# A change to a kernel

A Trainium2 kernel in Tile. Each change is traced through the code before it is run; then its result is given, and at the end why.

## The inputs

From the reference program:

~~~python
D_MODEL = 1024
BATCH = 1
SEQ = 1024
DEPTH = 1
CHUNK = 64
LEFT_CHUNKS = 8
BAND = (LEFT_CHUNKS + 1) * CHUNK
ATT_HEAD_DIM = 64
ATT_HEADS = D_MODEL // 128
ATT_WIDTH = ATT_HEADS * ATT_HEAD_DIM
REL_CLIP = 128
CONV_CH = D_MODEL // 4
CONV_K = 3
SG_WIDTH = D_MODEL // 4
SG_GROUPS = 4
SG_GROUP_DIM = SG_WIDTH // SG_GROUPS
SG_BLOCK = 128
GROUP_DIM = 64
MIX_WIDTH = ATT_WIDTH + CONV_CH + SG_WIDTH
N_GROUPS = MIX_WIDTH // GROUP_DIM
IN_WIDTH = 3 * ATT_WIDTH + 3 * CONV_CH + 2 * SG_WIDTH
D_FF = 4 * D_MODEL
EPS = 1e-6
kernel_name = "hybrid_chunk_attn_gconv_gmlp_trunk"
_first_inputs = setup_inputs
_narrow_inputs = setup_inputs
_drawn_inputs = setup_inputs
def setup_inputs(seed: int = 0) -> dict:
    key = jax.random.key(seed)
    ks = jax.random.split(key, 16)
    f32 = jnp.float32
    nrm = lambda k, shp, sc: jax.random.normal(k, shp, f32) * sc
    return {
        "x": nrm(ks[0], (BATCH, SEQ, D_MODEL), 1.0),
        "mix_norm_g": 1.0 + nrm(ks[1], (DEPTH, D_MODEL), 0.02),
        "w_in": nrm(ks[2], (DEPTH, D_MODEL, IN_WIDTH), D_MODEL ** -0.5),
        "rel_bias": nrm(ks[3], (DEPTH, ATT_HEADS, 2 * REL_CLIP + 1), 0.1),
        "conv_w": nrm(ks[4], (DEPTH, CONV_K, CONV_CH), CONV_K ** -0.5),
        "sg_ln_g": 1.0 + nrm(ks[5], (DEPTH, SG_WIDTH), 0.02),
        "sg_ln_b": nrm(ks[6], (DEPTH, SG_WIDTH), 0.02),
        "sg_w": nrm(ks[7], (DEPTH, SG_GROUPS, SG_BLOCK, SG_BLOCK), 0.5 * SG_BLOCK ** -0.5),
        "sg_b": 1.0 + nrm(ks[8], (DEPTH, SG_GROUPS, SG_BLOCK), 0.02),
        "group_norm_g": 1.0 + nrm(ks[9], (DEPTH, MIX_WIDTH), 0.02),
        "w_out": nrm(ks[10], (DEPTH, MIX_WIDTH, D_MODEL), 0.5 * MIX_WIDTH ** -0.5),
        "mlp_norm_g": 1.0 + nrm(ks[11], (DEPTH, D_MODEL), 0.02),
        "w_up": nrm(ks[12], (DEPTH, D_MODEL, D_FF), D_MODEL ** -0.5),
        "w_down": nrm(ks[13], (DEPTH, D_FF, D_MODEL), 0.5 * D_FF ** -0.5),
        "final_norm_g": 1.0 + nrm(ks[14], (D_MODEL,), 0.02),
    }
def setup_inputs(seed=0):
    import zlib
    import numpy as np
    out = dict(_first_inputs(seed))
    spreads = {}
    factors = {'mix_norm_g': 3.411,
     'sg_ln_g': 8.0,
     'sg_ln_b': 8.0,
     'sg_b': 8.0,
     'group_norm_g': 6.056,
     'mlp_norm_g': 5.096,
     'final_norm_g': 2.876}
    for name, (base, spread) in spreads.items():
        noise = np.random.default_rng([zlib.crc32(name.encode()), seed]).standard_normal(out[name].shape)
        drawn = base * np.exp(spread * noise) if base else spread * noise
        out[name] = __import__('jax').numpy.asarray(drawn.astype(out[name].dtype))
    for name, factor in factors.items():
        out[name] = (out[name] * factor).astype(out[name].dtype)
    return out
def setup_inputs(seed=0):
    out = dict(_narrow_inputs(seed))
    wider = {'sg_ln_g': 12.0, 'sg_ln_b': 12.0, 'sg_b': 12.0, 'final_norm_g': 3.25}
    for name, times in wider.items():
        mean = out[name].mean()
        out[name] = (mean + times * (out[name] - mean)).astype(out[name].dtype)
    return out
def setup_inputs(seed=0):
    import zlib
    import numpy as np
    out = dict(_drawn_inputs(seed))
    spreads = {}
    factors = {}
    for name, (base, spread) in spreads.items():
        noise = np.random.default_rng([zlib.crc32(name.encode()), seed]).standard_normal(out[name].shape)
        drawn = base * np.exp(spread * noise) if base else spread * noise
        out[name] = __import__('jax').numpy.asarray(drawn.astype(out[name].dtype))
    for name, factor in factors.items():
        out[name] = (out[name] * factor).astype(out[name].dtype)
    return out
~~~

## The kernel

This version passes the check below.

~~~python
from contextlib import ExitStack
import concourse.bass as bass
import concourse.tile as tile
from concourse import mybir
from concourse._compat import with_exitstack
from concourse.masks import make_identity
F32 = mybir.dt.float32
F32R = mybir.dt.float32r
AF = mybir.ActivationFunctionType
ALU = mybir.AluOpType
AX = mybir.AxisListType
PSUM = bass.MemoryType.PSUM
P = 128
T = 1024
D = 1024
NT = T // P
NK = D // P
HD = 64
NH = 8
CLIP = 128
EPS = 1e-6
NEG = -1e30
HALF = 512
C_V, C_BG, C_CG, C_XH, C_SU = 1024, 1536, 1792, 2048, 2304
NF = 4096 // P
TUNE = {"rate": [[2] * 16, [2] * 16, [2] * 16, [3] * 16], "a": 1, "pool": 0, "defer": 1, "drain": 1}
@with_exitstack
def trunk(ctx, tc, x, mix_g, w_in, rb_rev, conv_w, sg_ln_g, sg_ln_b, sg_w, sg_b,
          gn_g, w_out, mlp_g, w_up, w_down, fin_g, out):
    nc = tc.nc
    V, A, G, PE = nc.vector, nc.scalar, nc.gpsimd, nc.tensor
    load = nc.sync.dma_start
    const = ctx.enter_context(tc.tile_pool(name="const", bufs=1))
    W = ctx.enter_context(tc.tile_pool(name="W", bufs=2))
    L = ctx.enter_context(tc.tile_pool(name="L", bufs=1))
    sm = ctx.enter_context(tc.tile_pool(name="sm", bufs=8))
    SLOTS = {"N": 16, "QK": 6, "QC": 2, "VY": 10}
    def big(tag, shape, dt, name):
        return L.tile(shape, dt, tag=tag, bufs=SLOTS[tag], name=name)
    def raw_tile(shape, name):
        return W.tile(shape, F32, tag="wr", bufs=3, name=name)
    def split(raw, hi, lo):
        A.activation(hi, raw, AF.Copy)
        V.tensor_tensor(lo, raw, hi.bitcast(F32), op=ALU.subtract)
    def split_bg(raw, hi, lo):
        A.activation(hi, raw, AF.Copy)
        (G if TUNE["pool"] else V).tensor_tensor(lo, raw, hi.bitcast(F32), op=ALU.subtract)
    def load_w(src, name, raw=None, split=split):
        if raw is None:
            raw = raw_tile([P, NK, P], f"wr_{name}")
        load(raw, src.rearrange("(k p) m -> p k m", p=P))
        hi = W.tile([P, NK, P], F32R, tag="wh", name=f"wh_{name}")
        lo = W.tile([P, NK, P], F32R, tag="wl", name=f"wl_{name}")
        split(raw, hi, lo)
        return hi, lo
    def mm3(ps, sh, sl, mh, ml, start, stop):
        PE.matmul(ps, lhsT=sh, rhs=mh, start=start, stop=False)
        PE.matmul(ps, lhsT=sh, rhs=ml, start=False, stop=False)
        PE.matmul(ps, lhsT=sl, rhs=mh, start=False, stop=stop)
    ident = const.tile([P, P], F32, name="ident")
    make_identity(nc, ident)
    eps_t = const.tile([P, 1], F32, name="eps_t")
    G.memset(eps_t, EPS)
    mhalf = const.tile([P, 16], F32, name="mhalf")
    G.memset(mhalf, -0.5)
    cols = const.tile([P, 20], F32, name="cols")
    gneg = const.tile([P, 8], F32, name="gneg")
    ones = const.tile([P, P], F32R, name="ones")
    dram = ctx.enter_context(tc.tile_pool(name="dram", bufs=1, space=bass.MemoryType.DRAM))
    toep = dram.tile([NH, P, 384], F32, name="toep")
    def rstd_of(ss, n, scale):
        ms = sm.tile([P, 16], F32, tag="ms", name="ms")
        V.tensor_scalar(ms[:, :n], ss, scale, EPS, op0=ALU.mult, op1=ALU.add)
        r = sm.tile([P, 16], F32, tag="rs", name="rs")
        G.tensor_tensor(r[:, :n], ms[:, :n], mhalf[:, :n], op=ALU.pow)
        return r[:, :n]
    def rms_rows(src, g_bc, dst):
        ss = sm.tile([P, 1], F32, tag="ss", name="ss")
        A.activation(dst, src, AF.Square, accum_out=ss)
        r = rstd_of(ss, 1, 1.0 / D)
        V.scalar_tensor_tensor(dst, src, r, g_bc, op0=ALU.mult, op1=ALU.mult)
    class Rows:
        def __init__(self, name, tags):
            self.name = name
            self.tags = tags
            self.h = {}
            self.l = {}
        def alloc(self, hf, kp):
            if (hf, kp) not in self.h:
                tag = self.tags(hf, kp)
                self.h[hf, kp] = big(tag, [P, 2, HALF], F32R, f"{self.name}h{hf}{kp}")
                self.l[hf, kp] = big(tag, [P, 2, HALF], F32R, f"{self.name}l{hf}{kp}")
        def put(self, hf, kp, sl, ps):
            h, l = self.h[hf, kp], self.l[hf, kp]
            A.activation(h[:, :, sl], ps, AF.Copy)
            V.tensor_tensor(l[:, :, sl], ps, h.bitcast(F32)[:, :, sl], op=ALU.subtract)
        def hi(self, hf, k):
            return self.h[hf, k // 2][:, k % 2, :]
        def lo(self, hf, k):
            return self.l[hf, k // 2][:, k % 2, :]
    mixed = Rows("mx", lambda hf, kp: "QK" if kp == 3 or (hf, kp) == (0, 0) else "N")
    attn = ExitStack()
    AP_ = attn.enter_context(tc.tile_pool(name="att", bufs=2))
    psA = attn.enter_context(tc.tile_pool(name="psA", bufs=2, space=PSUM, reuse_waits="tile"))
    ring = {"tags": ["acc"], "i": 0}
    def acc_tile(name, tag=None):
        if tag is None:
            ring["i"] += 1
            tag = ring["tags"][ring["i"] % len(ring["tags"])]
        return psA.tile([P, 1024 if tag == "S" else HALF], F32, tag=tag, bufs=2,
                        name=name)[:, :HALF]
    def tmp(name, dt=F32, m=HALF):
        return AP_.tile([P, HALF], dt, tag="tmp", bufs=4, name=name)[:, :m]
    def wide(name):
        return psA.tile([P, 1024], F32, tag="S", bufs=2, name=name)
    n = Rows("n", lambda hf, kp: "N")
    v2 = {}
    gmix = big("VY", [P, D], F32, "gmix")
    def load_moving(c0, m, name, place):
        kk = 1024 // m
        out_ = []
        for j in range(NK // kk):
            raw = raw_tile([P, kk, m], f"wr_{name}{j}")
            load(raw, w_in[j * kk * P:(j + 1) * kk * P, c0:c0 + m].rearrange("(k p) m -> p k m", p=P))
            hi, lo = place(j, kk, m)
            split(raw, hi, lo)
            out_ += [(hi[:, i, :], lo[:, i, :]) for i in range(kk)]
        return out_
    def place_w(name):
        return lambda j, kk, m: (W.tile([P, kk, m], F32R, tag="wh", name=f"{name}h{j}"),
                                 W.tile([P, kk, m], F32R, tag="wl", name=f"{name}l{j}"))
    def place_v(j, kk, m):
        if j == 3:
            return place_w("wv")(j, kk, m)
        return [big("QK", [P, kk, m], F32R, f"wv{a}{j}") for a in "hl"]
    def token_proj(t, ws, m, name):
        hf, sl = t // 4, slice((t % 4) * P, (t % 4 + 1) * P)
        ps = acc_tile(name)[:, :m]
        for k in range(NK):
            mm3(ps, n.hi(hf, k)[:, sl], n.lo(hf, k)[:, sl], ws[k][0], ws[k][1],
                k == 0, k == NK - 1)
        return ps
    ring["tags"] = ["acc", "PT", "acc"]
    vf = []
    for t in range(NT):
        hf, sl = t // 4, slice((t % 4) * P, (t % 4 + 1) * P)
        for kp in range(4):
            n.alloc(hf, kp)
        xt = raw_tile([P, D], f"x{t}")
        load(xt, x[t * P:(t + 1) * P, :])
        if t == 0:
            load(gmix, mix_g.partition_broadcast(P))
        xn = big("VY", [P, D], F32, f"xn{t}")
        rms_rows(xt, gmix, xn)
        ps = wide(f"xT{t}").rearrange("p (k m) -> p k m", k=NK)
        for k in range(NK):
            PE.transpose(ps[:, k, :], xn[:, k * P:(k + 1) * P], ident)
        for kp in range(4):
            n.put(hf, kp, sl, ps[:, 2 * kp:2 * kp + 2, :])
        if t == 0:
            wv = load_moving(C_V, 512, "wv", place_v)
            vf = [big("VY", [P, NT, P], F32, f"vf{p}") for p in range(4)]
        ps = token_proj(t, wv, 512, f"v{t}")
        for p in range(4):
            A.activation(vf[p][:, t, :], ps[:, p * P:(p + 1) * P], AF.Copy)
    def expand_v(p):
        v4 = vf[p].rearrange("p t (h e) -> p t h e", h=2)
        for hf in range(2):
            v2[p, hf] = big("VY", [P, 4, 2, P], F32R, f"v2{p}{hf}")
            for j in range(2):
                src = v4[:, 4 * hf:4 * hf + 4, j]
                dst = v2[p, hf][:, :, j]
                A.activation(dst[:, :, 0:HD], src, AF.Copy)
                V.tensor_tensor(dst[:, :, HD:P], src, dst.bitcast(F32)[:, :, 0:HD], op=ALU.subtract)
    rows = tmp("rows", m=P)
    load(rows[0:8, :], gn_g.rearrange("(c p) -> c p", p=P))
    load(rows[8:14, :], conv_w.rearrange("j (c p) -> (j c) p", p=P))
    load(rows[14:18, :], sg_b)
    ps = acc_tile("colsT")
    PE.transpose(ps[:, 0:18], rows[0:18, :], ident[0:18, 0:18])
    V.tensor_copy(cols[:, 0:18], ps[:, 0:18])
    V.tensor_scalar(gneg, ps[:, 0:8], -0.5, None, op0=ALU.mult)
    gcol = cols[:, 0:8]
    tmpc = tmp("tmpc", m=P)
    G.memset(tmpc, 0.0)
    G.memset(tmpc[0:64, 0:64], 1.0 / HD)
    G.memset(tmpc[64:128, 64:128], 1.0 / HD)
    V.tensor_copy(ones, tmpc)
    sel = tmp("sel8", m=P)
    G.memset(sel, 1.0)
    for j in range(2):
        v = sel[0:8, j * HD:(j + 1) * HD]
        G.affine_select(out=v, in_=v, pattern=[[0, HD]], compare_op=ALU.is_ge, fill=0.0,
                        base=-4 * j, channel_multiplier=1)
        G.affine_select(out=v, in_=v, pattern=[[0, HD]], compare_op=ALU.is_ge, fill=0.0,
                        base=4 * j + 3, channel_multiplier=-1)
    sel8 = AP_.tile([8, P], F32R, tag="sel8", bufs=1, name="sel8")
    V.tensor_copy(sel8, sel[0:8, :])
    mask8 = AP_.tile([8, 4], F32, tag="mask8", bufs=1, name="mask8")
    V.tensor_tensor(mask8, ident[0:8, 0:4], ident[0:8, 4:8], op=ALU.add)
    tmpd = tmp("tmpd", m=P)
    G.memset(tmpd, 0.0)
    G.memset(tmpd[0:1, 64:128], 1.0)
    crow = AP_.tile([P, P], F32R, tag="crow", bufs=1, name="crow")
    V.tensor_copy(crow, tmpd)
    tmpe = tmp("tmpe", m=64)
    G.memset(tmpe, NEG)
    cneg = AP_.tile([P, 64], F32R, tag="cneg", bufs=1, name="cneg")
    V.tensor_copy(cneg, tmpe)
    for h2 in range(4):
        rbt = raw_tile([P, 2, 257], f"rbt{h2}")
        load(rbt, rb_rev[2 * h2:2 * h2 + 2, :].partition_broadcast(P))
        vt = big("VY", [P, 2, 384], F32, f"vt{h2}")
        G.memset(vt, 0.0)
        for j in range(2):
            V.tensor_scalar(vt[:, j, 127:384], rbt[:, j, :], rbt[:, j, 0:1], None, op0=ALU.subtract)
        load(toep[2 * h2:2 * h2 + 2].rearrange("h p i -> p h i"), vt)
    def bias_tile(h):
        b = AP_.tile([P, 256], F32, tag="bias", name=f"bias{h}")
        flat = toep[h].rearrange("p i -> (p i)")
        load(b, flat[127:127 + P * 383].rearrange("(p i) -> p i", i=383)[:, 0:256])
        G.memset(b[0:64, 192:256], NEG)
        return b
    def chan_proj(hf, w, name):
        ps = acc_tile(name)
        for k in range(NK):
            mm3(ps, w[0][:, k, :], w[1][:, k, :], n.hi(hf, k), n.lo(hf, k), k == 0, k == NK - 1)
            yield
        return ps
    fillq = []
    def fill(cnt):
        while cnt > 0 and fillq:
            try:
                next(fillq[0])
                cnt -= 1
            except StopIteration:
                fillq.pop(0)
    def drain():
        fill(1 << 30)
    def qk_proj(p, res):
        for nm, c0, sc in (("k", 512, 1.0), ("q", 0, 0.125)):
            c = big("QC", [P, T], F32, f"{nm}c{p}")
            w = load_w(w_in[:, c0 + p * P:c0 + (p + 1) * P], f"{nm}{p}",
                       raw=c.rearrange("p (k m) -> p k m", k=NK), split=split_bg if p else split)
            for hf in range(2):
                ps = yield from chan_proj(hf, w, f"{nm}{p}{hf}")
                A.activation(c[:, hf * HALF:(hf + 1) * HALF], ps, AF.Copy, scale=sc)
            res.append(c)
    def expand(p, j, kc, qc):
        a, b = slice(j * HD, (j + 1) * HD), slice((1 - j) * HD, (2 - j) * HD)
        kh = big("QK", [P, T], F32R, f"kh{p}{j}")
        kl = big("QK", [P, T], F32R, f"kl{p}{j}")
        q2 = big("QK", [P, T], F32R, f"q{p}{j}")
        A.activation(kh[a, :], kc[a, :], AF.Copy)
        load(kh.bitcast(F32)[b, :], kh.bitcast(F32)[a, :])
        V.tensor_tensor(kl[a, :], kc[a, :], kh.bitcast(F32)[a, :], op=ALU.subtract)
        load(kl.bitcast(F32)[b, :], kl.bitcast(F32)[a, :])
        A.activation(q2[a, :], qc[a, :], AF.Copy)
        V.tensor_tensor(q2[b, :], qc[a, :], q2.bitcast(F32)[a, :], op=ALU.subtract)
        return q2, kh, kl
    def group_norm(y, c, nm, lsum=None):
        ps = acc_tile(f"ms{nm}")
        if lsum is not None:
            l2 = sm.tile([P, 8], F32, tag="l2", bufs=2, name=f"l2{nm}")
            V.scalar_tensor_tensor(l2, lsum, EPS, lsum, op0=ALU.mult, op1=ALU.mult)
            pt = psA.tile([P, HALF], F32, tag="PT", bufs=2, name=f"lT{nm}")
            PE.transpose(pt[0:8, 0:P], l2, ident)
            l3 = tmp(f"l3{nm}")[0:8]
            V.tensor_tensor(l3.rearrange("p (a m) -> p a m", m=P),
                            pt[0:8, 0:P].unsqueeze(1).to_broadcast([8, 4, P]),
                            mask8.unsqueeze(2).to_broadcast([8, 4, P]), op=ALU.mult)
            lh, ll = tmp(f"lh{nm}", F32R)[0:8], tmp(f"ll{nm}", F32R)[0:8]
            split(l3, lh, ll)
            yield
            PE.matmul(ps, lhsT=sel8, rhs=lh, start=True, stop=False)
            PE.matmul(ps, lhsT=sel8, rhs=ll, start=False, stop=False)
        sqh = tmp(f"sqh{nm}", F32R)
        A.activation(sqh, y, AF.Square)
        sq = tmp(f"sq{nm}")
        A.activation(sq, y, AF.Square)
        sql = tmp(f"sql{nm}", F32R)
        V.tensor_tensor(sql, sq, sqh.bitcast(F32), op=ALU.subtract)
        yield
        PE.matmul(ps, lhsT=ones, rhs=sqh, start=lsum is None, stop=False)
        PE.matmul(ps, lhsT=ones, rhs=sql, start=False, stop=True)
        eps = EPS if lsum is None else 0.0
        y0 = tmp(f"y0{nm}")
        A.activation(y0, ps, AF.Ln, bias=eps_t if lsum is None else 0.0)
        A.activation(y0, y0, AF.Exp, scale=-0.5)
        yield
        a = tmp(f"ra{nm}")
        A.activation(a, y0, AF.Square)
        V.scalar_tensor_tensor(a, ps, eps, a, op0=ALU.add, op1=ALU.mult)
        V.scalar_tensor_tensor(a, a, -3.0, y0, op0=ALU.add, op1=ALU.mult)
        yield
        V.scalar_tensor_tensor(y, a, gneg[:, c:c + 1], y, op0=ALU.mult, op1=ALU.mult)
    ya = {}
    def attention(p, j, q2, kh, kl, rate, lsum):
        bias = bias_tile(2 * p + j)
        if j == 0:
            ya[p] = big("VY", [P, T], F32, f"ya{p}")
        y = ya[p]
        for hf in range(2):
            if j == 0:
                lsum[hf] = sm.tile([P, 8], F32, tag="lsum", bufs=4, name=f"lsum{p}{hf}")
            for tb in (4 * hf, 4 * hf + 2):
                pth = AP_.tile([P, 1280], F32R, tag="pth", bufs=2, name=f"pth{p}{tb}{j}")
                ptl = AP_.tile([P, 1280], F32R, tag="ptl", bufs=2, name=f"ptl{p}{tb}{j}")
                for t in (tb, tb + 1):
                    nm = f"{p}{j}{t}"
                    tq = t - tb
                    kb0 = max(0, t - 4)
                    nb = t - kb0 + 1
                    nfar = max(0, t - 1 - kb0)
                    lo = 512 - P * nfar
                    nlo = 512 if t else 640
                    qs = q2[:, t * P:(t + 1) * P]
                    s = wide(f"s{nm}")
                    if nfar:
                        ks = slice(kb0 * P, (t - 1) * P)
                        PE.matmul(s[:, lo:512], lhsT=qs, rhs=kh[:, ks], start=True, stop=False)
                        PE.matmul(s[:, lo:512], lhsT=qs, rhs=kl[:, ks], start=False, stop=(t < 4))
                        if t >= 4:
                            PE.matmul(s[:, lo:lo + 64], lhsT=crow, rhs=cneg, start=False, stop=True)
                    ks = slice((t - 1) * P if t else 0, (t + 1) * P)
                    PE.matmul(s[:, nlo:768], lhsT=qs, rhs=kh[:, ks], start=True, stop=False)
                    PE.matmul(s[:, nlo:768], lhsT=qs, rhs=kl[:, ks], start=False, stop=True)
                    u = j * 8 + t
                    fill(rate[u] - min(rate[u], TUNE["a"]))
                    st = sm.tile([P, 4], F32, tag="st", name=f"st{nm}")
                    V.tensor_tensor_reduce(out=s[:, nlo:768], in0=s[:, nlo:768], in1=bias[:, nlo - 512:256],
                                           op0=ALU.add, op1=ALU.max, scale=1.0, scalar=NEG, accum_out=st[:, 0:1])
                    if nfar:
                        V.tensor_reduce(st[:, 1:2], s[:, lo:512], axis=AX.X, op=ALU.max)
                        V.tensor_scalar(st[:, 2:3], st[:, 0:1], st[:, 1:2], -1.0, op0=ALU.max, op1=ALU.mult)
                    else:
                        lo = nlo
                        V.tensor_scalar(st[:, 2:3], st[:, 0:1], -1.0, None, op0=ALU.mult)
                    w = 768 - lo
                    pr = AP_.tile([P, 640], F32, tag="P", bufs=3, name=f"pr{nm}")
                    lc = 4 * j + t % 4
                    A.activation(pr[:, :w], s[:, lo:768], AF.Exp, bias=st[:, 2:3],
                                 accum_out=lsum[hf][:, lc:lc + 1])
                    for d0, d1 in ((0, min(nb, 4)), (4, nb)):
                        if d1 <= d0:
                            continue
                        pt = psA.tile([P, HALF], F32, tag="PT", bufs=2, name=f"pt{nm}{d0}")
                        for d in range(d0, d1):
                            b = nb - 1 - d
                            PE.transpose(pt[:, (d - d0) * P:(d - d0 + 1) * P], pr[:, b * P:(b + 1) * P], ident)
                        src = pt[:, 0:(d1 - d0) * P].rearrange("p (d m) -> p d m", m=P)
                        dh = pth.rearrange("p (d m) -> p d m", m=256)[:, d0:d1, tq * P:(tq + 1) * P]
                        dl = ptl.rearrange("p (d m) -> p d m", m=256)[:, d0:d1, tq * P:(tq + 1) * P]
                        A.activation(dh, src, AF.Copy)
                        V.tensor_tensor(dl, src, dh.bitcast(F32), op=ALU.subtract)
                    fill(min(rate[u], TUNE["a"]))
                av = acc_tile(f"av{p}{tb}{j}", "PT")
                kbs = [tb] + [kb for kb in range(max(0, tb - 4), tb)] + [tb + 1]
                for i, kb in enumerate(kbs):
                    d0 = max(0, tb - kb)
                    q0 = max(0, kb - tb)
                    off, cnt = d0 * 256 + q0 * P, min(2, 5 - d0) - q0
                    col = q0 * P
                    lhs = v2[p, kb // 4][:, kb % 4, j, :]
                    for ph, pt in ((0, pth), (1, ptl)):
                        if cnt == 2:
                            base = min(off, 512)
                            rhs = pt[:, base:base + 768].rearrange("p (i c) -> p i c", c=384)
                            rhs = rhs[:, :, off - base:off - base + P]
                        else:
                            rhs = pt[:, off:off + P].unsqueeze(1)
                        dst = av[:, col:col + cnt * P].rearrange("p (i c) -> p i c", c=P)
                        PE.matmul(dst, lhsT=lhs, rhs=rhs, start=(i == 0 and ph == 0),
                                  stop=(i == len(kbs) - 1 and ph == 1))
                ol = tmp(f"ol{p}{tb}{j}", m=256)[0:HD]
                A.activation(ol, av[HD:P, 0:256], AF.Copy)
                V.tensor_tensor(y[j * HD:(j + 1) * HD, tb * P:(tb + 2) * P], av[0:HD, 0:256], ol, op=ALU.add)
            if j == 1:
                gn = group_norm(y[:, hf * HALF:(hf + 1) * HALF], p, f"a{p}{hf}", lsum[hf])
                if TUNE["defer"] and p < 3:
                    fillq.append(gn)
                else:
                    list(gn)
    def split_mixed(c, hf, y):
        mixed.alloc(hf, c // 2)
        split(y, mixed.hi(hf, c), mixed.lo(hf, c))
    zs = {}
    def conv_c(cc):
        zs[cc] = raw_tile([P, T], f"z{cc}")
        w = load_w(w_in[:, C_CG + cc * P:C_CG + (cc + 1) * P], f"cg{cc}", split=split_bg)
        for hf in range(2):
            ps = yield from chan_proj(hf, w, f"cg{cc}{hf}")
            A.activation(zs[cc][:, hf * HALF:(hf + 1) * HALF], ps, AF.Copy)
    def conv_x(cc):
        z = zs[cc]
        w = load_w(w_in[:, C_XH + cc * P:C_XH + (cc + 1) * P], f"xh{cc}", split=split_bg)
        for hf in range(2):
            ps = yield from chan_proj(hf, w, f"xh{cc}{hf}")
            sl = slice(hf * HALF, (hf + 1) * HALF)
            V.tensor_tensor(z[:, sl], ps, z[:, sl], op=ALU.mult)
    def conv_g(cc):
        z = zs[cc]
        y = big("VY", [P, T], F32, f"yb{cc}")
        yb[cc] = y
        wj = [cols[:, 8 + 2 * j + cc:9 + 2 * j + cc] for j in range(3)]
        A.activation(y, z, AF.Copy, scale=wj[2])
        V.scalar_tensor_tensor(y[:, 1:T], z[:, 0:T - 1], wj[1], y[:, 1:T], op0=ALU.mult, op1=ALU.add)
        V.scalar_tensor_tensor(y[:, 2:T], z[:, 0:T - 2], wj[0], y[:, 2:T], op0=ALU.mult, op1=ALU.add)
        w = load_w(w_in[:, C_BG + cc * P:C_BG + (cc + 1) * P], f"bg{cc}", split=split_bg)
        for hf in range(2):
            ps = yield from chan_proj(hf, w, f"bg{cc}{hf}")
            sl = slice(hf * HALF, (hf + 1) * HALF)
            V.tensor_tensor(y[:, sl], ps, y[:, sl], op=ALU.mult)
            yield from group_norm(y[:, sl], 4 + cc, f"b{cc}{hf}")
    def sgu(u, between):
        sgw = raw_tile([P, 4, P], "sgw")
        load(sgw, sg_w.rearrange("g t s -> t g s"))
        ps = acc_tile("sgwT")
        for g in range(4):
            PE.transpose(ps[:, g * P:(g + 1) * P], sgw[:, g, :], ident)
        wsT = tmp("wsT").rearrange("p (g t) -> p g t", g=4)
        A.activation(wsT, ps.rearrange("p (g t) -> p g t", g=4), AF.Copy)
        G.affine_select(out=wsT, in_=wsT, pattern=[[0, 4], [1, P]], compare_op=ALU.is_ge,
                        fill=0.0, base=0, channel_multiplier=-1)
        wsh, wsl = [AP_.tile([P, 4, P], F32R, tag="P", bufs=3, name=f"wsT{a}") for a in "hl"]
        split(wsT, wsh, wsl)
        lnr = raw_tile([P, 2, 256], "lnr")
        load(lnr[:, 0, :], sg_ln_g.partition_broadcast(P))
        load(lnr[:, 1, :], sg_ln_b.partition_broadcast(P))
        ln = AP_.tile([P, 2, 256], F32, tag="P", bufs=3, name="ln")
        V.tensor_copy(ln, lnr)
        ws = load_moving(C_SU + 256, 256, "ws", lambda j, kk, m: [
            AP_.tile([P, 5, 256], F32R, tag=t_, bufs=2, name=f"ws{t_}{j}")[:, 0:kk] for t_ in ("pth", "ptl")])
        vh = [big("VY", [P, 2, NT, HD], F32R, f"vh{i}") for i in range(2)]
        vl = [big("VY", [P, 2, NT, HD], F32R, f"vl{i}") for i in range(2)]
        for t in range(NT):
            ps = token_proj(t, ws, 256, f"sv{t}")
            gv = tmp(f"gv{t}", m=256)
            A.activation(gv, ps, AF.Gelu)
            bs = sm.tile([P, 6], F32, tag="bs", name="bs")
            V.bn_stats(bs, gv)
            mv = sm.tile([P, 2], F32, tag="mv", name="mv")
            V.bn_aggr(mv, bs)
            r = rstd_of(mv[:, 1:2], 1, 1.0)
            V.tensor_scalar(gv, gv, mv[:, 0:1], r, op0=ALU.subtract, op1=ALU.mult)
            V.tensor_tensor(gv, gv, ln[:, 0], op=ALU.mult)
            V.tensor_tensor(gv, gv, ln[:, 1], op=ALU.add)
            g4 = gv.rearrange("p (i g e) -> p i g e", i=2, g=2)
            for i in range(2):
                split(g4[:, i], vh[i][:, :, t, :], vl[i][:, :, t, :])
        ws = load_moving(C_SU, 256, "wu", place_w("wu"))
        u += [big("VY", [P, 4, 256], F32, f"u{i}") for i in range(2)]
        for t in range(NT):
            ps = token_proj(t, ws, 256, f"su{t}")
            A.activation(u[t // 4][:, t % 4, :], ps, AF.Gelu)
        tc.keep_in_program_order(A.preload_act_table_set("natural_log_exp_and_others"))
        between()
        for g in range(4):
            ps = acc_tile(f"sg{g}")
            i, j = g // 2, g % 2
            mm3(ps, wsh[:, g, :], wsl[:, g, :], vh[i][:, j].rearrange("p a b -> p (a b)"),
                vl[i][:, j].rearrange("p a b -> p (a b)"), True, True)
            for hf in range(2):
                us = u[hf][:, :, g * HD:(g + 1) * HD]
                pv = ps[:, hf * 256:(hf + 1) * 256].rearrange("p (a b) -> p a b", b=HD)
                V.scalar_tensor_tensor(us, pv, cols[:, 14 + g:15 + g], us, op0=ALU.add, op1=ALU.mult)
    def sgu_norm(u):
        for hf in range(2):
            u3 = u[hf].rearrange("p a (g e) -> p (a g) e", e=HD)
            ss = sm.tile([P, 16], F32, tag="ss16", name="ss16")
            for i in range(2):
                sq = tmp(f"sqc{hf}{i}").rearrange("p (a e) -> p a e", e=HD)
                A.activation(sq, u3[:, 8 * i:8 * i + 8], AF.Square)
                V.tensor_reduce(ss[:, 8 * i:8 * i + 8], sq, axis=AX.X, op=ALU.add)
            r = rstd_of(ss, 16, 1.0 / HD)
            for _ in range(12):
                yield
            V.tensor_tensor(u3, u3, r.unsqueeze(2).to_broadcast([P, 16, HD]), op=ALU.mult)
    def sgu_rows(u):
        for hf in range(2):
            mixed.alloc(hf, 3)
            for cc in range(2):
                ps = acc_tile(f"uT{hf}{cc}")
                for a in range(4):
                    PE.transpose(ps[:, a * P:(a + 1) * P], u[hf][:, a, cc * P:(cc + 1) * P], ident)
                c = 6 + cc
                A.activation(mixed.hi(hf, c), ps, AF.Copy, scale=gcol[:, c:c + 1])
                V.scalar_tensor_tensor(mixed.lo(hf, c), ps, gcol[:, c:c + 1], mixed.hi(hf, c).bitcast(F32),
                                       op0=ALU.mult, op1=ALU.subtract)
    ring["tags"] = ["acc", "S", "PT", "acc", "S"]
    qk = []
    fillq.append(qk_proj(0, qk))
    drain()
    u, heads = [], []
    def between():
        heads.extend(expand(0, j, *qk) for j in range(2))
        expand_v(0)
    sgu(u, between)
    ring["tags"] = ["acc"]
    yb = {}
    def prepare(p, got):
        qk = []
        yield from qk_proj(p, qk)
        got.append(expand(p, 0, *qk))
        yield
        got.append(expand(p, 1, *qk))
        expand_v(p)
        yield
    pieces = ((conv_c(0),), (conv_x(0), sgu_norm(u)), (conv_c(1),), (conv_x(1), conv_g(0), conv_g(1)))
    for p in range(4):
        nxt = []
        if p < 3:
            fillq.append(prepare(p + 1, nxt))
        fillq.extend(pieces[p])
        lsum = {}
        for j in range(2):
            attention(p, j, *heads[j], TUNE["rate"][p], lsum)
        if p < 3 and TUNE["drain"]:
            drain()
        while p < 3 and len(nxt) < 2:
            fill(1)
        heads = nxt
    ring["tags"] = ["acc", "S", "PT", "S", "acc"]
    drain()
    sgu_rows(u)
    for hf in range(2):
        for p in range(4):
            split_mixed(p, hf, ya[p][:, hf * HALF:(hf + 1) * HALF])
        for cc in range(2):
            split_mixed(4 + cc, hf, yb[cc][:, hf * HALF:(hf + 1) * HALF])
    attn.close()
    M = ctx.enter_context(tc.tile_pool(name="mlp", bufs=2, reuse_waits="tile"))
    psB = ctx.enter_context(tc.tile_pool(name="psB", bufs=6, space=PSUM, reuse_waits="tile"))
    def bank(name):
        return psB.tile([P, HALF], F32, tag="b", name=name)
    corder = [0, 1, 6, 7, 2, 3, 4, 5]
    wo = {}
    for c in corder:
        raw = raw_tile([P, D], f"wr_o{c}")
        load(raw, w_out[c * P:(c + 1) * P, :])
        tag = "QC" if c == 0 else "VY" if c in (1, 2, 6, 7) else "N"
        hi = big(tag, [P, D], F32R, f"woh{c}")
        lo = big(tag, [P, D], F32R, f"wol{c}")
        split(raw, hi, lo)
        wo[c] = (hi, lo)
    h = {}
    n2 = Rows("m", lambda hf, kp: "N" if kp > 1 else "QC" if (hf, kp) == (1, 1) else "QK")
    gmlp = raw_tile([P, D], "gmlp")
    load(gmlp, mlp_g.partition_broadcast(P))
    for hf in range(2):
        for ch in range(2):
            cs = slice(ch * HALF, (ch + 1) * HALF)
            ps = [bank(f"o{hf}{ch}{a}") for a in range(4)]
            for i, c in enumerate(corder):
                for a in range(4):
                    sl = slice(a * P, (a + 1) * P)
                    mm3(ps[a], mixed.hi(hf, c)[:, sl], mixed.lo(hf, c)[:, sl],
                        wo[c][0][:, cs], wo[c][1][:, cs], i == 0, i == NK - 1)
            for a in range(4):
                t = 4 * hf + a
                if ch == 0:
                    h[t] = M.tile([P, D], F32, tag="H", bufs=8, name=f"h{t}")
                xr = raw_tile([P, HALF], f"xr{t}{ch}")
                load(xr, x[t * P:(t + 1) * P, cs])
                V.tensor_tensor(h[t][:, cs], ps[a], xr, op=ALU.add)
        for kp in range(4):
            n2.alloc(hf, kp)
        for a in range(4):
            t = 4 * hf + a
            sl = slice(a * P, (a + 1) * P)
            xn = big("VY", [P, D], F32, f"xn2{t}")
            rms_rows(h[t], gmlp, xn)
            for kq in range(2):
                ps = psB.tile([P, HALF], F32, tag="t", bufs=2, name=f"hT{t}{kq}").rearrange("p (k m) -> p k m", k=4)
                for k in range(4):
                    PE.transpose(ps[:, k, :], xn[:, (kq * 4 + k) * P:(kq * 4 + k + 1) * P], ident)
                for kp in range(2):
                    n2.put(hf, kq * 2 + kp, sl, ps[:, 2 * kp:2 * kp + 2, :])
    hid = {}
    def up(f):
        w = load_w(w_up[:, f * P:(f + 1) * P], f"u{f}")
        hh = big("N", [P, T], F32R, f"hh{f}")
        hl = big("N", [P, T], F32R, f"hl{f}")
        hid[f] = (hh, hl)
        for hf in range(2):
            sl = slice(hf * HALF, (hf + 1) * HALF)
            ps = bank(f"u{f}{hf}")
            for k in range(NK):
                mm3(ps, w[0][:, k, :], w[1][:, k, :], n2.hi(hf, k), n2.lo(hf, k), k == 0, k == NK - 1)
            r = M.tile([P, HALF], F32, tag="relu", name=f"r{f}{hf}")
            A.activation(r, ps, AF.Relu)
            A.activation(hh[:, sl], r, AF.Square)
            A.activation(r, r, AF.Square)
            V.tensor_tensor(hl[:, sl], r, hh.bitcast(F32)[:, sl], op=ALU.subtract)
    def load_down(f):
        raw = raw_tile([P, D], f"wr_d{f}")
        load(raw, w_down[f * P:(f + 1) * P, :])
        hi = big("VY", [P, D], F32R, f"wdh{f}")
        lo = big("VY", [P, D], F32R, f"wdl{f}")
        split(raw, hi, lo)
        return hi, lo
    def down_mm(ps, f, t, wd, cs, start, stop):
        sl = slice(t * P, (t + 1) * P)
        mm3(ps, hid[f][0][:, sl], hid[f][1][:, sl], wd[0][:, cs], wd[1][:, cs], start, stop)
    def down(fs, last):
        wd = {f: load_down(f) for f in fs}
        if not last:
            for hf in range(2):
                for ch in range(2):
                    cs = slice(ch * HALF, (ch + 1) * HALF)
                    ps = [bank(f"d{fs[0]}{hf}{ch}{a}") for a in range(4)]
                    for f in fs:
                        for a in range(4):
                            down_mm(ps[a], f, 4 * hf + a, wd[f], cs, f == fs[0], f == fs[-1])
                    for a in range(4):
                        t = 4 * hf + a
                        V.tensor_tensor(h[t][:, cs], ps[a], h[t][:, cs], op=ALU.add)
            return
        gfin = raw_tile([P, D], "gfin")
        load(gfin, fin_g.partition_broadcast(P))
        for t in range(NT):
            for ch in range(2):
                cs = slice(ch * HALF, (ch + 1) * HALF)
                ps = bank(f"d{fs[0]}{t}{ch}")
                for f in fs:
                    down_mm(ps, f, t, wd[f], cs, f == fs[0], f == fs[-1])
                V.tensor_tensor(h[t][:, cs], ps, h[t][:, cs], op=ALU.add)
            o = big("VY", [P, D], F32, f"o{t}")
            rms_rows(h[t], gfin, o)
            load(out[t * P:(t + 1) * P, :], o)
    FB = 2
    nbk = NF // FB
    for f in range(FB):
        up(f)
    for b in range(nbk):
        fs = [b * FB + i for i in range(FB)]
        if b + 1 < nbk:
            up((b + 1) * FB)
        down(fs, b == nbk - 1)
        if b + 1 < nbk:
            for i in range(1, FB):
                up((b + 1) * FB + i)
_INS = ["x", "mix_norm_g", "w_in", "rel_bias", "conv_w", "sg_ln_g", "sg_ln_b", "sg_w", "sg_b",
        "group_norm_g", "w_out", "mlp_norm_g", "w_up", "w_down", "final_norm_g"]
def kernel(**inputs):
    import numpy as np
    import concourse.bacc as bacc
    from concourse.bass_utils import run_bass_kernel_spmd
    nc = bacc.Bacc("TRN2", target_bir_lowering=False, num_devices=1)
    arrays, args = {}, []
    for name in _INS:
        a = np.asarray(inputs[name])
        if name != "final_norm_g":
            a = a[0]
        if name == "rel_bias":
            a = a[:, ::-1]
        a = np.ascontiguousarray(a)
        arrays[f"in_{name}"] = a
        args.append(nc.dram_tensor(f"in_{name}", a.shape, mybir.dt.from_np(a.dtype), kind="ExternalInput").ap())
    args.append(nc.dram_tensor("out_y", (T, D), F32, kind="ExternalOutput").ap())
    with tile.TileContext(nc) as tc:
        trunk(tc, *args)
    r = run_bass_kernel_spmd(nc, [arrays], core_ids=[0])
    return np.asarray(r.results[0]["out_y"]).reshape(1, T, D)
~~~

## The check

Each version is built for the chip and then run in the instruction-level simulator with its race detector on. The run must end, and the outputs must be finite and agree with the reference within bounds. A version can fail by a data race, a semaphore race, a deadlock, NaN or inf, wrong values, a read of memory that it has not written, or a refusal by the build. The simulator fills memory that was never written with NaN and refuses most reads of bytes that still belong to an earlier tile. Tile gives a tile its slot at its first write; tiles of one tag take their slots in the order in which the code first writes them, while other ready work may be reordered; a deadlock over slots is found when the kernel is built.

## Change 1, to the kernel above

~~~diff
--- before.py
+++ after.py
@@ -23,7 +23,7 @@
 HALF = 512
 C_V, C_BG, C_CG, C_XH, C_SU = 1024, 1536, 1792, 2048, 2304
 NF = 4096 // P
-TUNE = {"rate": [[2] * 16, [2] * 16, [2] * 16, [3] * 16], "a": 1, "pool": 0, "defer": 1, "drain": 1}
+TUNE = {"rate": [[0] * 16, [0] * 16, [0] * 16, [2] * 16], "a": 1, "pool": 0, "defer": 1, "drain": 1}
 @with_exitstack
 def trunk(ctx, tc, x, mix_g, w_in, rb_rev, conv_w, sg_ln_g, sg_ln_b, sg_w, sg_b,
           gn_g, w_out, mlp_g, w_up, w_down, fin_g, out):
@@ -98,7 +98,7 @@
             return self.h[hf, k // 2][:, k % 2, :]
         def lo(self, hf, k):
             return self.l[hf, k // 2][:, k % 2, :]
-    mixed = Rows("mx", lambda hf, kp: "QK" if kp == 3 or (hf, kp) == (0, 0) else "N")
+    mixed = Rows("mx", lambda hf, kp: "QK" if kp == 3 else "QC" if (hf, kp) == (0, 0) else "N")
     attn = ExitStack()
     AP_ = attn.enter_context(tc.tile_pool(name="att", bufs=2))
     psA = attn.enter_context(tc.tile_pool(name="psA", bufs=2, space=PSUM, reuse_waits="tile"))
@@ -464,7 +464,7 @@
                 us = u[hf][:, :, g * HD:(g + 1) * HD]
                 pv = ps[:, hf * 256:(hf + 1) * 256].rearrange("p (a b) -> p a b", b=HD)
                 V.scalar_tensor_tensor(us, pv, cols[:, 14 + g:15 + g], us, op0=ALU.add, op1=ALU.mult)
-    def sgu_norm(u):
+    def sgu_stat(u, rs):
         for hf in range(2):
             u3 = u[hf].rearrange("p a (g e) -> p (a g) e", e=HD)
             ss = sm.tile([P, 16], F32, tag="ss16", name="ss16")
@@ -472,10 +472,13 @@
                 sq = tmp(f"sqc{hf}{i}").rearrange("p (a e) -> p a e", e=HD)
                 A.activation(sq, u3[:, 8 * i:8 * i + 8], AF.Square)
                 V.tensor_reduce(ss[:, 8 * i:8 * i + 8], sq, axis=AX.X, op=ALU.add)
-            r = rstd_of(ss, 16, 1.0 / HD)
-            for _ in range(12):
                 yield
-            V.tensor_tensor(u3, u3, r.unsqueeze(2).to_broadcast([P, 16, HD]), op=ALU.mult)
+            rs.append(rstd_of(ss, 16, 1.0 / HD))
+    def sgu_norm(u, rs):
+        for hf in range(2):
+            u3 = u[hf].rearrange("p a (g e) -> p (a g) e", e=HD)
+            V.tensor_tensor(u3, u3, rs[hf].unsqueeze(2).to_broadcast([P, 16, HD]), op=ALU.mult)
+            yield
     def sgu_rows(u):
         for hf in range(2):
             mixed.alloc(hf, 3)
@@ -506,7 +509,8 @@
         got.append(expand(p, 1, *qk))
         expand_v(p)
         yield
-    pieces = ((conv_c(0),), (conv_x(0), sgu_norm(u)), (conv_c(1),), (conv_x(1), conv_g(0), conv_g(1)))
+    rs = []
+    pieces = ((conv_c(0),), (sgu_stat(u, rs), conv_x(0), sgu_norm(u, rs)), (conv_c(1),), (conv_x(1), conv_g(0), conv_g(1)))
     for p in range(4):
         nxt = []
         if p < 3:
@@ -520,14 +524,15 @@
         while p < 3 and len(nxt) < 2:
             fill(1)
         heads = nxt
+    def split_half(hf, ps):
+        for p in ps:
+            y = ya[p] if p < 4 else yb[p - 4]
+            split_mixed(p, hf, y[:, hf * HALF:(hf + 1) * HALF])
     ring["tags"] = ["acc", "S", "PT", "S", "acc"]
+    split_half(0, (0, 1))
     drain()
     sgu_rows(u)
-    for hf in range(2):
-        for p in range(4):
-            split_mixed(p, hf, ya[p][:, hf * HALF:(hf + 1) * HALF])
-        for cc in range(2):
-            split_mixed(4 + cc, hf, yb[cc][:, hf * HALF:(hf + 1) * HALF])
+    split_half(0, (2, 3, 4, 5))
     attn.close()
     M = ctx.enter_context(tc.tile_pool(name="mlp", bufs=2, reuse_waits="tile"))
     psB = ctx.enter_context(tc.tile_pool(name="psB", bufs=6, space=PSUM, reuse_waits="tile"))
@@ -538,16 +543,18 @@
     for c in corder:
         raw = raw_tile([P, D], f"wr_o{c}")
         load(raw, w_out[c * P:(c + 1) * P, :])
-        tag = "QC" if c == 0 else "VY" if c in (1, 2, 6, 7) else "N"
+        tag = "QK" if c == 0 else "VY" if c in (1, 2, 6, 7) else "N"
         hi = big(tag, [P, D], F32R, f"woh{c}")
         lo = big(tag, [P, D], F32R, f"wol{c}")
         split(raw, hi, lo)
         wo[c] = (hi, lo)
     h = {}
-    n2 = Rows("m", lambda hf, kp: "N" if kp > 1 else "QC" if (hf, kp) == (1, 1) else "QK")
+    n2 = Rows("m", lambda hf, kp: "N" if kp > 1 else "QC" if (hf, kp) == (0, 0) else "QK")
     gmlp = raw_tile([P, D], "gmlp")
     load(gmlp, mlp_g.partition_broadcast(P))
     for hf in range(2):
+        if hf:
+            split_half(1, range(6))
         for ch in range(2):
             cs = slice(ch * HALF, (ch + 1) * HALF)
             ps = [bank(f"o{hf}{ch}{a}") for a in range(4)]
~~~

### Trace

1. The hunks in order.
   - `TUNE["rate"]` goes to 0 for p = 0..2 and to 2 for p = 3. It alters only how many filler steps are emitted inside `attention`.
   - `mixed`: (0,0) moves from tag QK to QC.
   - `sgu_norm` splits into `sgu_stat(u, rs)`, which makes the `rs` tiles, and `sgu_norm(u, rs)`, which multiplies the VY tiles `u`.
   - `pieces[1]` becomes stat, `conv_x(0)`, norm.
   - `split_half` replaces the loop that split both halves. Half 0 is split before `attn.close()`, half 1 inside the output projection at `if hf:`. Tiles: `ya`, `yb` (VY), `mixed` (QC, N).
   - `wo[0]` moves from QC to QK; in `n2` the QC pair moves from (1,1) to (0,0).

2. Rate 0: does any filler get lost? `fill(rate[u] - min(rate[u], TUNE["a"]))` is `fill(0)` and the second call is `fill(0)` too. For p = 0..2 everything queued runs at `drain()` after the two attention calls: `prepare(p+1)`, the pieces, and the deferred `group_norm` generators appended behind them. So `nxt` holds two heads before `heads = nxt`. For p = 3 the fillers run at rate 2 and the later `drain()` finishes them. Nothing is dropped.

3. Who writes `rs` before the read? The queue takes generators in order, so `sgu_stat` ends with two entries in `rs` before `sgu_norm` starts. The two `rs` tiles share a tag with `bufs=8`. Between them and their reads stands only `conv_x(0)`, which calls no `rstd_of`. The operands match the removed line (`[P,16]` broadcast to `[P,16,HD]`, on VectorE). `sgu_rows(u)` comes after the drains. Closed.

4. Early split: are `ya[0]` and `ya[1]` normalised when `split_half(0, (0, 1))` reads them? Their `group_norm` generators were queued at p = 0 and 1 and drained there. `ya[3]` is normed by `list(gn)`, `ya[2]` at the p = 2 drain, `yb` by the drain before `split_half(0, (2, 3, 4, 5))`. Values are sound.

5. QC, 2 slots. Order of first writes: the k and q tiles of p = 0..3, then `mixed` (0,0) h and l, then `n2` (0,0) h and l. The p = 3 pair is last read by `expand(3, ...)`; `mixed` (0,0) is last read by the half-0 projection, which precedes `n2.put` for half 0. No cycle within this tag.

6. QK, 6 slots. After the heads: `mixed` (0,3) and (1,3) take 4, `wo[0]` takes 2, total 6. Then `n2` (0,1) needs 2, freed when the half-0 projection is done with `mixed` (0,3). `n2` (1,0) and (1,1) need 4, freed by `mixed` (1,3) and `wo[0]` after half 1. This fits.

7. N, 16 slots. New order of first writes: `mixed` (0,1), (0,2) = 4; `wo` 3, 4, 5 = 6; `n2` (0,2), (0,3) = 4; `mixed` (1,0), (1,1), (1,2) = 6; then `n2` (1,2), (1,3). By count, 20 tiles stand before the last group, and 4 (`mixed` (0,1), (0,2)) are released by the half-0 projection, so 16 live fits exactly. The order matters, however: the first write of `mixed` (1,0), in `split_half(1, range(6))`, follows in the code the first writes of `n2` (0,2) and (0,3), made by `n2.put` at the end of the hf = 0 trip. So half 1 of `mixed` cannot get an N slot before those.

8. VY, 10 slots: who holds them now? During attention p = 3 the live set is at most `ya` 4, `yb` 2, `u` 2, `v2` 2 = 10, which would fill the tag. Then `v2` is released after the last attention and `u` after `sgu_rows`, leaving 10 - 6 = 4 free. `ya[p]` and `yb[cc]` are single `[P, T]` tiles covering both halves. Their last readers are now the half-1 reads `y[:, hf * HALF:(hf + 1) * HALF]` with hf = 1. Before the change both halves were read ahead of the `wo` loop, so all six were released first.

9. Next VY requests: `tag = "QK" if c == 0 else "VY" if c in (1, 2, 6, 7) else "N"`. In `corder` = 0, 1, 6, 7, 2, 3, 4, 5 the VY tiles are `woh1`, `wol1`, `woh6`, `wol6`, `woh7`, `wol7`, `woh2`, `wol2`: 8 tiles. The four free slots serve c = 1 and c = 6; `woh7` waits for an `ya` or `yb` release.

10. Can the scheduler hoist the half-1 split to release one? Other ready work may be reordered, so hoisting alone is not excluded. But the split of p = 0 first writes `mixed` (1,0), tag N, which by step 7 comes after `n2` (0,2). Splits for p = 2 and up write (1,1) and (1,2), later still in N. No half-1 split can therefore run, and all six `ya`/`yb` tiles stay held.

11. Does `n2` (0,2) need `woh7`? `n2.put` reads transposes of `xn2`, made by `rms_rows(h[t], ...)`. `h[t]` adds `ps[a]`, which sums over all of `corder` (`i == NK - 1` ends the group), c = 7 included. `xn2` also needs a VY slot, behind `woh7` in tag order. The cycle is: `woh7` waits for the release of `ya`/`yb`; that waits for the half-1 split; that waits for its place in N behind `n2` (0,2); that waits for the half-0 projection; that waits for `woh7`. No reordering breaks it, because each link is a data dependence, a wait for a slot that is held, or the order within one tag.

12. Remaining places. The `wr` tag (3 slots) is held by `z0` and `z1` until `conv_g`, leaving one slot for weight loads; the conv pieces keep their order. PSUM tiles, tags and matmul groups are not altered, and each new operand keeps the engine and memory of the old one. `attn.close()` releases pools that `split_half(1, ...)` does not use, since `ya`, `yb` and `mixed` belong to pool `L`. No second fault appears.

13. Weighing. Values, initialisation and operand legality close. The slot cycle of steps 8 to 11 is certain on every schedule and is found while slots are assigned, before any simulation. The forecast is a deadlock over VY and N slots, reported at build time.

Verdict before the run: it deadlocks (chance of passing: 3 in 100).

### Result

The version deadlocked.

~~~text
DeadlockException: Deadlock detected!
Tile woh7_4328 (needed by I-4330, InstActivation from kernel.py::43) is waiting for a slot of tag 'VY' of pool 'L' (bufs=10); all of that tag's slots are held by woh1_4316, woh6_4322, wol1_4317, wol6_4323, ya0_1407, ya1_2101, ya2_2818, ya3_3512, yb0_3793, yb1_4160.
Tile o012_4476 (needed by I-4484, InstMatmult from kernel.py::57) is waiting for a slot of tag 'b' of pool 'psB' (bufs=6); all of that tag's slots are held by o000_4358, o001_4359, o002_4360, o003_4361, o010_4474, o011_4475.
Tile xr00_4459 (needed by I-4460, InstDMACopy from kernel.py::571) is waiting for a slot of tag 'wr' of pool 'W' (bufs=3); all of that tag's slots are held by gmlp_4356, wr_o2_4332, wr_o7_4326.
If the tiles on a line above must be live at the same time, raise bufs= for their tag or give some of them another tag.
  line 668, in kernel: with tile.TileContext(nc) as tc:
~~~

## Why change 1 failed

Another version passed the same check. Against the failing version:

~~~diff
--- before.py
+++ after.py
@@ -23,7 +23,7 @@
 HALF = 512
 C_V, C_BG, C_CG, C_XH, C_SU = 1024, 1536, 1792, 2048, 2304
 NF = 4096 // P
-TUNE = {"rate": [[0] * 16, [0] * 16, [0] * 16, [2] * 16], "a": 1, "pool": 0, "defer": 1, "drain": 1}
+TUNE = {"sp": 1, "rate": [[0] * 16, [0] * 16, [0] * 16, [2] * 16], "a": 1, "pool": 0, "defer": 1, "drain": 1}
 @with_exitstack
 def trunk(ctx, tc, x, mix_g, w_in, rb_rev, conv_w, sg_ln_g, sg_ln_b, sg_w, sg_b,
           gn_g, w_out, mlp_g, w_up, w_down, fin_g, out):
@@ -98,7 +98,7 @@
             return self.h[hf, k // 2][:, k % 2, :]
         def lo(self, hf, k):
             return self.l[hf, k // 2][:, k % 2, :]
-    mixed = Rows("mx", lambda hf, kp: "QK" if kp == 3 else "QC" if (hf, kp) == (0, 0) else "N")
+    mixed = Rows("mx", lambda hf, kp: "QK" if kp == 3 else "QC" if (hf, kp) == (0, 0) else "VY" if hf else "N")
     attn = ExitStack()
     AP_ = attn.enter_context(tc.tile_pool(name="att", bufs=2))
     psA = attn.enter_context(tc.tile_pool(name="psA", bufs=2, space=PSUM, reuse_waits="tile"))
@@ -543,7 +543,7 @@
     for c in corder:
         raw = raw_tile([P, D], f"wr_o{c}")
         load(raw, w_out[c * P:(c + 1) * P, :])
-        tag = "QK" if c == 0 else "VY" if c in (1, 2, 6, 7) else "N"
+        tag = "QK" if c == 0 else "VY" if c == 1 else "N"
         hi = big(tag, [P, D], F32R, f"woh{c}")
         lo = big(tag, [P, D], F32R, f"wol{c}")
         split(raw, hi, lo)
@@ -553,9 +553,9 @@
     gmlp = raw_tile([P, D], "gmlp")
     load(gmlp, mlp_g.partition_broadcast(P))
     for hf in range(2):
-        if hf:
-            split_half(1, range(6))
         for ch in range(2):
+            if hf == 0 and ch == TUNE["sp"]:
+                split_half(1, range(6))
             cs = slice(ch * HALF, (ch + 1) * HALF)
             ps = [bank(f"o{hf}{ch}{a}") for a in range(4)]
             for i, c in enumerate(corder):
~~~

The message's VY line lists ten holders: `ya0` to `ya3`, `yb0`, `yb1`, and `woh1`, `wol1`, `woh6`, `wol6`. That is 6 + 4, the whole tag, and `woh7` waits.

The change caused it by moving the half-1 reads of `ya` and `yb` into `if hf: split_half(1, range(6))`. Each of these is one `[P, T]` tile, so it stays held until its second half is read. Before the change both halves were split ahead of the `wo` loop, which freed all six. Now c = 1, 6, 7, 2 ask for 8 VY tiles with 4 free.

Reordering cannot help. The half-1 split first writes `mixed` (1,0) in tag N, after `n2` (0,2) and (0,3) by the same-tag rule stated in the check. Those need the half-0 projection, whose sums include c = 7. The waits on tags `b` and `wr` likely follow from this.

The repair cures the demand. `"VY" if c == 1 else "N"` cuts the weights to 2 VY tiles, giving 6 + 2 = 8. `"VY" if hf else "N"` gives `mixed` (1,0) the last two; later pairs use slots that `ya` releases. N then holds 4 `mixed` and 12 weight tiles, exactly 16. The move to `ch == TUNE["sp"]` puts the split ahead of `xn2`; whether the retagging alone would suffice is not run.

The trace in hindsight. The forecast was right, and by the cause the message names. Steps 8 and 9 decided it: 10 - 6 = 4 free slots against 8 requested tiles, so `woh7` is the first to wait, with exactly the ten holders listed. Steps 10 and 11 supplied the rest: the N order shuts out a hoisted half-1 split, and the projection needs c = 7. The recounts of QC, QK and N (4 + 6 + 4 + 6 = 20) hold. Step 12's "PSUM tiles, tags and matmul groups are not altered" is too strong: at p = 3 the rate falls from 3 to 2, so more `acc_tile` calls of `conv_g` fall to the last `drain()`, where `ring["tags"]` also gives out S and PT; the message shows no fault from it. The trace did not foresee the `b` and `wr` waits, which likely follow from the VY one. The result does not by itself test the closures on `rs` and the early split, since no program ran; the passing version's printed hunks leave both unaltered.

To carry over. When a change delays the last read of tiles that share a slot tag, count the tiles still held at each later request of that tag, and check whether the delayed read itself waits on that request through its own output's tag.
